# A change to a kernel

A Trainium2 kernel in Tile. Each change is traced through the code before it is run; then its result is given, and at the end why.

## The inputs

From the reference program:

~~~python
D_MODEL = 1024
BATCH = 1
SEQ = 256
DEPTH = 2
DEC_BATCH = 1
DEC_SEQ = 32
PAST_LEN = 256
CHUNK = 64
N_META = 16
WINDOW = 128
WINDOW_CHUNKS = WINDOW // CHUNK
SWA_CACHE = min(WINDOW, PAST_LEN)
ATTN_HEADS = 8
ATTN_KV_HEADS = 2
HEAD_DIM = 64
GROUP = ATTN_HEADS // ATTN_KV_HEADS
ATTN_SCALE = HEAD_DIM ** -0.5
RET_HEADS = 8
RET_DK = 64
RET_DV = 64
ATTN_WIDTH = ATTN_HEADS * HEAD_DIM
KV_WIDTH = ATTN_KV_HEADS * HEAD_DIM
RET_QK_WIDTH = RET_HEADS * RET_DK
RET_V_WIDTH = RET_HEADS * RET_DV
MIX_WIDTH = ATTN_WIDTH + RET_V_WIDTH
IN_WIDTH = ATTN_WIDTH + 2 * KV_WIDTH + 2 * RET_QK_WIDTH + 2 * RET_V_WIDTH
SPLIT_POINTS = (ATTN_WIDTH,
                ATTN_WIDTH + KV_WIDTH,
                ATTN_WIDTH + 2 * KV_WIDTH,
                ATTN_WIDTH + 2 * KV_WIDTH + RET_QK_WIDTH,
                ATTN_WIDTH + 2 * KV_WIDTH + 2 * RET_QK_WIDTH,
                ATTN_WIDTH + 2 * KV_WIDTH + 2 * RET_QK_WIDTH + RET_V_WIDTH)
D_FF = 2816
ROPE_BASE = 10000.0
def setup_inputs(seed: int = 0) -> dict:
    key = jax.random.key(seed)
    ks = jax.random.split(key, 20)
    def nrm(k, shape, scale):
        return scale * jax.random.normal(k, shape, jnp.float32)
    def gain(k, shape):
        return 1.0 + 0.1 * jax.random.normal(k, shape, jnp.float32)
    return {
        'x_prompt': nrm(ks[0], (BATCH, SEQ, D_MODEL), 1.0),
        'x_sample': nrm(ks[1], (DEC_BATCH, DEC_SEQ, D_MODEL), 1.0),
        'cache_swa_k': nrm(ks[2], (DEPTH, DEC_BATCH, SWA_CACHE, ATTN_KV_HEADS, HEAD_DIM), 1.0),
        'cache_swa_v': nrm(ks[3], (DEPTH, DEC_BATCH, SWA_CACHE, ATTN_KV_HEADS, HEAD_DIM), 1.0),
        'state_ret': nrm(ks[4], (DEPTH, DEC_BATCH, RET_HEADS, RET_DK, RET_DV), 1.0),
        'meta_tokens': nrm(ks[5], (N_META, D_MODEL), 1.0),
        'w_in': nrm(ks[6], (DEPTH, D_MODEL, IN_WIDTH), D_MODEL ** -0.5),
        'w_out': nrm(ks[7], (DEPTH, MIX_WIDTH, D_MODEL), MIX_WIDTH ** -0.5),
        'attn_sinks': nrm(ks[8], (DEPTH, ATTN_HEADS), 0.5),
        'ffn1_w_in': nrm(ks[9], (DEPTH, D_MODEL, 2 * D_FF), D_MODEL ** -0.5),
        'ffn1_w_out': nrm(ks[10], (DEPTH, D_FF, D_MODEL), D_FF ** -0.5),
        'ffn2_w_in': nrm(ks[11], (DEPTH, D_MODEL, 2 * D_FF), D_MODEL ** -0.5),
        'ffn2_w_out': nrm(ks[12], (DEPTH, D_FF, D_MODEL), D_FF ** -0.5),
        'norm_ffn1_pre': gain(ks[13], (DEPTH, D_MODEL)),
        'norm_ffn1_post': gain(ks[14], (DEPTH, D_MODEL)),
        'norm_mix_pre': gain(ks[15], (DEPTH, D_MODEL)),
        'norm_mix_post': gain(ks[16], (DEPTH, D_MODEL)),
        'norm_ffn2_pre': gain(ks[17], (DEPTH, D_MODEL)),
        'norm_ffn2_post': gain(ks[18], (DEPTH, D_MODEL)),
        'final_norm': gain(ks[19], (D_MODEL,)),
    }
def setup_inputs(seed=0):
    import zlib
    import numpy as np
    out = dict(_drawn_inputs(seed))
    spreads = {}
    factors = {'attn_sinks': 8.0}
    for name, (base, spread) in spreads.items():
        noise = np.random.default_rng([zlib.crc32(name.encode()), seed]).standard_normal(out[name].shape)
        drawn = base * np.exp(spread * noise) if base else spread * noise
        out[name] = __import__('jax').numpy.asarray(drawn.astype(out[name].dtype))
    for name, factor in factors.items():
        out[name] = (out[name] * factor).astype(out[name].dtype)
    return out
~~~

## The kernel

This version passes the check below. Parts that the changes do not touch are left out, as marked.

~~~python
from contextlib import ExitStack
import numpy as np
import concourse.bass as bass
import concourse.tile as tile
from concourse import mybir
from concourse._compat import with_exitstack
F32 = mybir.dt.float32
F32R = mybir.dt.float32r
ACTF = mybir.ActivationFunctionType
ALU = mybir.AluOpType
AXX = mybir.AxisListType.X
P = 128
DM = 1024
KD = DM // P
DEPTH = 2
NMETA = 16
SEQ = 256
DEC = 32
CH = 64
N = NMETA + SEQ + DEC
SA = NMETA + SEQ
DFF = 2816
KF = DFF // P
INW = 2816
H = 8
HD = 64
TEND = SEQ + CH
EPS = 1e-6
TT = ((0, 128), (128, 128), (256, 48))
C_RK, C_RQ, C_RV, C_Q, C_K, C_G = 1280, 768, 1792, 0, 512, 2304
WIN = {1: (0, 80), 2: (0, 144), 3: (16, 208), 4: (80, 272)}
VP = {"E": (0, 80), "F": (80, 144), "G": (16, 144), "I": (144, 272), "S": (272, 304)}
PIECES = {1: (("E", 80),), 2: (("E", 80), ("F", 64)), 3: (("G", 128), ("I", 64)), 4: (("F", 64), ("I", 128))}
BUFS = 10
AHEAD = 8
RAWS = 4
def shape_tables():
    pos = np.concatenate([np.arange(CH - NMETA, TEND), np.arange(DEC)]).astype(np.float64)
    f = 10000.0 ** (-np.arange(HD // 2, dtype=np.float64) / (HD // 2))
    fr = np.tile(f, 4)
# ... lines 41 to 49 left out
    same = ((key >= 256) & (key < SA) & (qi < SA)) | ((key >= SA) & (qi >= SA))
# ... lines 51 to 70 left out
def tile_hybrid_step(ctx, tc, I, O):
    nc = tc.nc
    PE, ACT, DVE, POOL, SP = nc.tensor, nc.scalar, nc.vector, nc.gpsimd, nc.sync
    const = ctx.enter_context(tc.tile_pool(name="const", bufs=1))
    wp = ctx.enter_context(tc.tile_pool(name="wp", bufs=1))
    ap = ctx.enter_context(tc.tile_pool(name="ap", bufs=1))
    ps = ctx.enter_context(tc.tile_pool(name="ps", bufs=8, space=bass.MemoryType.PSUM))
    ctx.enter_context(tc.manual_schedule())
    def bank():
        return ps.tile([P, 512], F32, tag="bk", name="bk")
    chunks = []
    def ch_ffn_in(w):
        v = w.rearrange("(k p) (s c) -> p k s c", p=P, s=2)
        for g in range(KF // 2):
            for kk in range(KD // 2):
                chunks.append((v[:, 2 * kk:2 * kk + 2, :, g * 256:(g + 1) * 256], dict(k=2, s=2)))
    def ch_cols(w, c0, nk):
        v = w.rearrange("(k p) c -> p k c", p=P)
        for kk in range(nk // 2):
            chunks.append((v[:, 2 * kk:2 * kk + 2, c0:c0 + 512], dict(k=2)))
    def ch_pair(w, c0):
        v = w.rearrange("(k p) c -> p k c", p=P)
        for kk in range(KD // 4):
            chunks.append((v[:, 4 * kk:4 * kk + 4, c0:c0 + 256], dict(k=4)))
    def ch_qkv(w):
        v = w[:, 0:1024].rearrange("(k p) (s c) -> p k s c", p=P, s=2)
        for kk in range(KD // 2):
            chunks.append((v[:, 2 * kk:2 * kk + 2, :, 0:256], dict(k=2, s=2)))
    for l in range(DEPTH):
        ch_ffn_in(I["ffn1_w_in"][l])
        ch_cols(I["ffn1_w_out"][l], 0, KF)
        ch_cols(I["ffn1_w_out"][l], 512, KF)
        ch_qkv(I["w_in"][l])
        for c0 in (C_Q + 256, C_RK, C_RQ, C_RV, C_RK + 256, C_RQ + 256, C_RV + 256, C_G, C_G + 256):
            ch_pair(I["w_in"][l], c0)
        ch_cols(I["w_out"][l], 0, KD)
        ch_cols(I["w_out"][l], 512, KD)
        ch_ffn_in(I["ffn2_w_in"][l])
        ch_cols(I["ffn2_w_out"][l], 0, KF)
        ch_cols(I["ffn2_w_out"][l], 512, KF)
    raws, split = {}, {}
    st = {"dma": 0, "split": 0, "use": 0, "free": 0, "cap": 1 << 30, "ramp": 0}
    def load_to(c):
        while st["dma"] < min(c, len(chunks)):
            src, dims = chunks[st["dma"]]
            r = wp.tile([P, 1024], F32, tag="raw", bufs=RAWS, name="raw")
            if "s" in dims:
                v = r.rearrange("p (k s c) -> p k s c", **dims)
                for s in range(2):
                    SP.dma_start(out=v[:, :, s], in_=src[:, :, s])
            else:
                SP.dma_start(out=r.rearrange("p (k c) -> p k c", **dims), in_=src)
            raws[st["dma"]] = r
            st["dma"] += 1
    def split_one():
# ... lines 126 to 128 left out
        hi = wp.tile([P, 512], F32R, tag="hi", bufs=BUFS, name="hi")
        lo = wp.tile([P, 512], F32R, tag="lo", bufs=BUFS, name="lo")
        ACT.activation(out=hi, in_=r, func=ACTF.Copy)
        DVE.tensor_tensor(out=lo, in0=r, in1=hi.bitcast(F32), op=ALU.subtract)
# ... lines 133 to 137 left out
    def advance(most=2):
        while most and st["split"] < min(st["free"] + AHEAD, 2 * len(chunks)) and st["split"] < st["cap"]:
            split_one()
            most -= 1
    def piece():
        i = st["use"]
        st["use"] += 1
        while st["split"] <= i:
            split_one()
        return split.pop(i)
# ... lines 148 to 150 left out
    A, R = threads["a"], threads["r"]
    def tick(ns):
        clock[0] += ns
        advance()
        while later and later[0][0] <= clock[0]:
            later.pop(0)[1]()
        for nm, q in threads.items():
            if q and clock[0] >= q[0][1]:
                q.pop(0)[0]()
    def flush():
        while later:
            later.pop(0)[1]()
        while threads["a"] or threads["r"]:
            for q in threads.values():
                if q:
                    q.pop(0)[0]()
    def mm3(out, w, c, xh, xl, first, last):
        hi, lo = w
        a, b = hi[:, c * P:(c + 1) * P], lo[:, c * P:(c + 1) * P]
        PE.matmul(out=out, lhsT=a, rhs=xh, start=first, stop=False)
        PE.matmul(out=out, lhsT=b, rhs=xh, start=False, stop=False)
        PE.matmul(out=out, lhsT=a, rhs=xl, start=False, stop=last)
    def group4(nk, xh, xl, n, order, done):
        bk = [bank() for _ in range(4)]
        for k in range(nk - 2):
            w = piece()
            for m in range(4):
                mm3(bk[m][:, :n], w, m, xh(k), xl(k), k == 0, False)
            st["free"] += 1
            tick(1550)
        ws = [piece() for _ in range(2)]
        for i, m in enumerate(order):
            for j in range(2):
                k = nk - 2 + j
                mm3(bk[m][:, :n], ws[j], m, xh(k), xl(k), k == 0, k == nk - 1)
            done(m, bk)
            if i == 3:
                st["free"] += 2
            tick(775)
        return bk
    def group2(xh, xl, n, done):
        bk = [bank() for _ in range(2)]
# ... lines 193 to 206 left out
    def cload(name, shape, eng=ACT):
        t = const.tile(shape, F32, name="c_" + name)
        eng.dma_start(out=t, in_=I[name])
        return t
    ident = cload("ident", [P, P])
    x = ap.tile([P, KD, N], F32, tag="x", name="x")
    gcol = const.tile([P, 96], F32, name="gcol")
    ones = const.tile([P, P], F32, name="ones")
    DVE.memset(ones, 1.0)
    epst = const.tile([P, 1], F32, name="epst")
    DVE.memset(epst, EPS)
    with tc.tile_pool(name="xin", bufs=1, reuse_waits="tile") as xin:
        xtok = [xin.tile([P, DM], F32, name=f"xt{t}") for t in range(3)]
        gr = xin.tile([16, P], F32, name="gr")
# ... lines 221 to 228 left out
        for _ in range(12):
            PE.matmul(out=warm[:, 0:P], lhsT=ones, rhs=ones, start=True, stop=True)
        def x_in(hf):
            for t, (t0, tn) in enumerate(TT):
                b = bank()
                for k in range(4):
                    PE.transpose(out=b[:, k * P:k * P + tn], in_=xtok[t][0:tn, (4 * hf + k) * P:(4 * hf + k + 1) * P],
                                 identity=ident[0:tn, 0:tn])
                src = b.rearrange("p (k t) -> p k t", k=4)[:, :, 0:tn]
                dst = x[:, 4 * hf:4 * hf + 4, t0:t0 + tn]
                if t == 1:
                    ACT.activation(out=dst, in_=src, func=ACTF.Copy)
                else:
                    DVE.tensor_copy(dst, src)
        x_in(0)
        gb = bank()
        PE.transpose(out=gb[:, 0:16], in_=gr, identity=ident[0:16, 0:16])
        DVE.tensor_copy(gcol[:, 0:16], gb[:, 0:16])
        split_one()
        x_in(1)
    def gain(i, l, k):
        c = 16 * i + 8 * l + k
        return gcol[:, c:c + 1]
    rot = const.tile([P, 2, N], F32, name="rot")
    kdec = const.tile([P, 4, H], F32, name="kdec")
    gqt = const.tile([P, 4, DEC], F32, name="gqt")
    fint = const.tile([P, 8], F32, name="fint")
    blk = const.tile([P, P], F32, name="blk")
    sinkp = const.tile([P, DEPTH, 4], F32, name="sinkp")
    sinks = const.tile([P, DEPTH, 2], F32, name="sinks")
    sinkm = const.tile([P, 2], F32, name="sinkm")
    nsinkp = const.tile([P, DEPTH, 4], F32, name="nsinkp")
    nsinks = const.tile([P, DEPTH, 2], F32, name="nsinks")
    nsinkm = const.tile([P, 2], F32, name="nsinkm")
    sk = I["attn_sinks"]
    def sink_ap(off, dims):
        return bass.AP(tensor=sk.tensor, offset=off, ap=dims)
    gr5 = const.tile([80, P], F32, name="gr5")
    def late_gains():
        gb = bank()
        PE.transpose(out=gb[:, 0:80], in_=gr5, identity=ident[0:80, 0:80])
        DVE.tensor_copy(gcol[:, 16:96], gb[:, 0:80])
        for i in (1, 5):
            DVE.tensor_scalar(out=gcol[:, 16 * i:16 * i + 16], in0=gcol[:, 16 * i:16 * i + 16], scalar1=0.5,
                              scalar2=None, op0=ALU.mult)
# ... lines 274 to 285 left out
                POOL.dma_start(out=O["sample_swa_" + nm][l, 0, 0:P - DEC], in_=I["cache_swa_" + nm][l, 0, DEC:P])
        for a, b in ((nsinkp, sinkp), (nsinks, sinks), (nsinkm[0:64], sinkm[0:64])):
            POOL.tensor_scalar(out=a, in0=b, scalar1=-1.0, scalar2=None, op0=ALU.mult)
    def new_act():
        return [ap.tile([P, 4, N], F32R, tag="act", bufs=4, name="act") for _ in range(4)]
    def act_hi(k, ua, pre):
        ACT.activation(out=ua[k // 4][:, k % 4, T0:], in_=x[:, k, T0:], func=ACTF.Copy, scale=gain(*pre, k))
    def act_lo(k, ua, pre):
        DVE.scalar_tensor_tensor(out=ua[2 + k // 4][:, k % 4, T0:], in0=x[:, k, T0:], scalar=gain(*pre, k),
                                 in1=ua[k // 4][:, k % 4, T0:].bitcast(F32), op0=ALU.mult, op1=ALU.subtract)
    def stat_sq(k, acc):
        sq = ap.tile([P, N], F32, tag="sq", bufs=2, name="sq")
        ACT.activation(out=sq[:, T0:], in_=x[:, k, T0:], func=ACTF.Square)
        if k == 0:
            POOL.tensor_copy(acc[:, T0:], sq[:, T0:])
        else:
            POOL.tensor_tensor(out=acc[:, T0:], in0=acc[:, T0:], in1=sq[:, T0:], op=ALU.add)
    def small(name, tag=None, bufs=1):
        return ap.tile([P, N], F32, tag=tag or name, bufs=bufs, name=name)
    def pre_norm(pre, prev):
        ua = new_act()
        acc = small("acc")
        rb = small("rb")
        for k in range(KD + 1):
            if k < KD:
                if prev:
                    prev.step(k)
                act_hi(k, ua, pre)
            if k:
                act_lo(k - 1, ua, pre)
                stat_sq(k - 1, acc)
            if prev is None:
                split_one()
        st["cap"] = st["use"] + 14
        def stats():
            b = bank()
            PE.matmul(out=b[:, T0:N], lhsT=ones, rhs=acc[:, T0:], start=True, stop=True)
            sd = small("sd")
            if prev is None:
                ACT.activation(out=sd[:, T0:], in_=b[:, T0:N], func=ACTF.Sqrt, scale=1.0 / DM, bias=epst)
            else:
                DVE.scalar_tensor_tensor(out=sd[:, T0:], in0=b[:, T0:N], scalar=1.0 / DM, in1=prev.se[:, T0:], op0=ALU.mult,
                                         op1=ALU.add)
                ACT.activation(out=sd[:, T0:], in_=sd[:, T0:], func=ACTF.Sqrt)
            DVE.reciprocal(out=rb[:, T0:], in_=sd[:, T0:])
            st["cap"] = 1 << 30
        return (lambda k: ua[k // 4][:, k % 4, T0:]), (lambda k: ua[2 + k // 4][:, k % 4, T0:]), rb, stats
    T0 = 0
    class Post:
        def __init__(self, post):
            self.post = post
            self.yg = ap.tile([P, 4, N], F32, tag="act", bufs=4, name="yg")
            self.acc = small("acc")
            self.b2 = None
            self.last = None
        def done0(self, m, bk):
            y = bk[m][:, :N - T0]
            sq = ap.tile([P, N], F32, tag="sq", bufs=2, name="sq")
            ACT.activation(out=sq[:, T0:], in_=y, func=ACTF.Square)
            DVE.tensor_scalar(out=self.yg[:, m, T0:], in0=y, scalar1=gain(*self.post, m), scalar2=None, op0=ALU.mult)
            if m == 0:
                POOL.tensor_copy(self.acc[:, T0:], sq[:, T0:])
            else:
                POOL.tensor_tensor(out=self.acc[:, T0:], in0=self.acc[:, T0:], in1=sq[:, T0:], op=ALU.add)
        def done1(self, m, bk):
            self.bk = bk
            y = bk[m][:, :N - T0]
            sq = ap.tile([P, N], F32, tag="sq", bufs=2, name="sq")
            ACT.activation(out=sq[:, T0:], in_=y, func=ACTF.Square)
            if m < 3:
                DVE.tensor_tensor(out=self.acc[:, T0:], in0=self.acc[:, T0:], in1=sq[:, T0:], op=ALU.add)
            else:
                self.last = sq
        def finish(self):
            b = bank()
            PE.matmul(out=b[:, T0:N], lhsT=ones, rhs=self.acc[:, T0:], start=True, stop=False)
            PE.matmul(out=b[:, T0:N], lhsT=ones, rhs=self.last[:, T0:], start=False, stop=True)
            s = small("s")
            se = small("se")
            ACT.activation(out=s[:, T0:], in_=b[:, T0:N], func=ACTF.Sqrt, scale=1.0 / DM, bias=epst)
            self.s, self.se = s, se
        def step(self, k):
            if k == 0:
                for j in range(4, KD):
                    POOL.tensor_tensor(out=x[:, j, T0:], in0=x[:, j, T0:], in1=self.s[:, T0:], op=ALU.mult)
            if k < 4:
                DVE.tensor_tensor(out=x[:, k, T0:], in0=x[:, k, T0:], in1=self.s[:, T0:], op=ALU.mult)
            if k < 4:
                DVE.tensor_tensor(out=x[:, k, T0:], in0=x[:, k, T0:], in1=self.yg[:, k, T0:], op=ALU.add)
            else:
                DVE.scalar_tensor_tensor(out=x[:, k, T0:], in0=self.bk[k - 4][:, :N - T0], scalar=gain(*self.post, k),
                                         in1=x[:, k, T0:], op0=ALU.mult, op1=ALU.add)
            if k == KD - 1:
                ACT.activation(out=self.se[:, T0:], in_=self.s[:, T0:], func=ACTF.Square, scale=EPS ** 0.5)
        def unscale(self):
            rs = small("rs")
            DVE.reciprocal(out=rs[:, T0:], in_=self.s[:, T0:])
            for k in range(KD):
                POOL.tensor_tensor(out=x[:, k, T0:], in0=x[:, k, T0:], in1=rs[:, T0:], op=ALU.mult)
    def ffn(pre, post, prev, last=False):
        xh, xl, rb, stats = pre_norm(pre, prev)
        n = N - T0
        with tc.tile_pool(name="ffn", bufs=1, reuse_waits="tile") as fp:
            hh = [fp.tile([P, N], F32R, name=f"hh{j}") for j in range(KF)]
            hl = [fp.tile([P, N], F32R, name=f"hl{j}") for j in range(KF)]
# ... lines 391 to 393 left out
            def pair(g, j, bk):
                a = 2 * g + j
                tg = fp.tile([P, N], F32, tag="tg", bufs=2, name="tg")
                sg = fp.tile([P, N], F32, tag="sg", bufs=2, name="sg")
                tu = fp.tile([P, N], F32, tag="tu", bufs=2, name="tu")
                DVE.tensor_tensor(out=tg[:, T0:], in0=bk[j][:, :n], in1=rb[:, T0:], op=ALU.mult)
                ACT.activation(out=sg[:, T0:], in_=tg[:, T0:], func=ACTF.Silu)
                DVE.tensor_tensor(out=tu[:, T0:], in0=bk[2 + j][:, :n], in1=rb[:, T0:], op=ALU.mult)
                DVE.tensor_tensor(out=tu[:, T0:], in0=tu[:, T0:], in1=sg[:, T0:], op=ALU.mult)
                ACT.activation(out=hh[a][:, T0:], in_=tu[:, T0:], func=ACTF.Copy)
                DVE.tensor_tensor(out=hl[a][:, T0:], in0=tu[:, T0:], in1=hh[a][:, T0:].bitcast(F32), op=ALU.subtract)
            def done(g):
                def f(m, bk):
                    if g and m >= 2:
                        pair(g, m - 2, bk)
                return f
# ... lines 410 to 436 left out
    class Final:
        TN = 96
        def start(self, fp):
            self.fp = fp
            self.gf = fp.tile([P, DM], F32, name="gf")
            SP.dma_start(out=self.gf, in_=bass.AP(tensor=I["final_norm"].tensor, offset=0, ap=[[0, P], [1, DM]]))
            self.xt = fp.tile([P, 3, DM], F32, name="xtm")
            self.xg = fp.tile([P, 3, DM], F32, name="xgm")
            self.sq = fp.tile([P, DM], F32, name="sqm")
            self.sm = fp.tile([P, 5, 4], F32, name="smm")
            self.tb = {}
        def tok(self, t):
            return slice(NMETA + self.TN * t, NMETA + self.TN * t + self.TN)
        def x_in(self, t, hf):
            b = bank()
            for k in range(4):
                PE.transpose(out=b[0:self.TN, k * P:(k + 1) * P], in_=x[:, 4 * hf + k, self.tok(t)], identity=ident)
            ACT.activation(out=self.xt[0:self.TN, t, hf * 512:hf * 512 + 512], in_=b[0:self.TN], func=ACTF.Copy)
        def y_in(self):
            for t in range(3):
                self.tb[t, 0] = bank()
                for k in range(4):
                    PE.transpose(out=self.tb[t, 0][0:self.TN, k * P:(k + 1) * P], in_=self.p.yg[:, k, self.tok(t)],
                                 identity=ident)
            self.yg2 = ap.tile([P, 4, N], F32, tag="act", bufs=4, name="yg2")
        def tr(self, m):
            for t in range(3):
                if m == 0:
                    self.tb[t, 1] = bank()
                PE.transpose(out=self.tb[t, 1][0:self.TN, m * P:(m + 1) * P], in_=self.yg2[:, m, self.tok(t)], identity=ident)
        def done1(self, m, bk):
            y = bk[m][:, :N - T0]
            DVE.tensor_scalar(out=self.yg2[:, m, T0:], in0=y, scalar1=gain(*self.p.post, 4 + m), scalar2=None, op0=ALU.mult)
            self.p.done1(m, bk)
            if m:
                self.tr(m - 1)
        def finish(self):
            n, sm, p = self.TN, self.sm, self.p
            sb = bank()
            for i, a in enumerate((p.acc, p.last)):
                for t in range(3):
                    PE.matmul(out=sb[0:n, 4 * i + t:4 * i + t + 1], lhsT=a[:, self.tok(t)], rhs=ones[:, 0:1], start=True,
                              stop=True)
            self.tr(3)
            v, s, q, w, r2 = (sm[0:n, i, 0:3] for i in range(5))
            DVE.tensor_copy(s, sb[0:n, 0:3])
            DVE.tensor_tensor(out=v, in0=sb[0:n, 4:7], in1=s, op=ALU.add)
            ACT.activation(out=v, in_=v, func=ACTF.Sqrt, scale=1.0 / DM, bias=epst[0:n])
            DVE.reciprocal(out=v, in_=v)
            for t in range(3):
                for hf in range(2):
                    xs = self.xt[0:n, t, hf * 512:hf * 512 + 512]
                    DVE.scalar_tensor_tensor(out=xs, in0=self.tb[t, hf][0:n], scalar=v[:, t:t + 1], in1=xs, op0=ALU.mult,
                                             op1=ALU.add)
                xt = self.xt[0:n, t]
                ACT.activation(out=self.sq[0:n], in_=xt, func=ACTF.Square, accum_out=w[:, t:t + 1])
                ACT.activation(out=r2[:, t:t + 1], in_=w[:, t:t + 1], func=ACTF.Sqrt, scale=1.0 / DM, bias=epst[0:n])
                if t == 1:
                    POOL.tensor_tensor(out=self.xg[0:n, t], in0=xt, in1=self.gf[0:n], op=ALU.mult)
            for t in range(3):
                xt, xg = self.xt[0:n, t], self.xg[0:n, t]
                DVE.reciprocal(out=r2[:, t:t + 1], in_=r2[:, t:t + 1])
                if t == 1:
                    ACT.activation(out=xg, in_=xg, func=ACTF.Copy, scale=r2[:, t:t + 1])
                else:
                    DVE.scalar_tensor_tensor(out=xg, in0=xt, scalar=r2[:, t:t + 1], in1=self.gf[0:n], op0=ALU.mult,
# ... lines 503 to 510 left out
    def mixer(l, prev):
        nonlocal T0
        lastl = l == DEPTH - 1
        xh, xl, rb, stats = pre_norm((2, l), prev)
        with tc.tile_pool(name="mix", bufs=1, reuse_waits="tile") as mp:
            def tl(name, shape, dt=F32, tag=None, bufs=1):
                return mp.tile(shape, dt, tag=tag or name, bufs=bufs, name=name)
# ... lines 518 to 533 left out
            if not lastl:
                qm = tl("qm", [P, 2, 2, 2, NMETA])
                POOL.memset(qm, 0.0)
            at = [tl(f"at{i}", [P, 496]) for i in range(3)]
            for a in at:
                POOL.memset(a[:, SA:N], 0.0)
            kr = tl("kr", [P, 4, N])
            vt = tl("vt", [P, 3, 4 * P])
            qg = tl("qg", [P, 4, 2, DEC])
            cr = tl("cr", [P, 2, N])
            kd = tl("kd", [P, 2, N])
            kc = tl("kc", [P, 2, P])
            vpc = {nm: tl("vp" + nm, [P, P]) for nm in VP}
            mh = [tl("mh0", [P, 4, N], F32R), None]
            ml = [tl("ml0", [P, 4, N], F32R), None]
            stt = tl("stt", [P, 2, 4, HD])
            ia = nsinkp[:, l], nsinks[:, l]
            sinkP, sinkS = sinkp[:, l], sinks[:, l]
            def rot_tables():
                POOL.tensor_tensor(out=cr, in0=rot, in1=rb.rearrange("p (o t) -> p o t", o=1).to_broadcast([P, 2, N]),
                                  op=ALU.mult)
            def rotate(bk, i, dst):
# ... lines 556 to 562 left out
                for q in range(4):
                    o = q ^ 1
                    SP.dma_start(out=t3[32 * q:32 * q + 32], in_=t2[32 * o:32 * o + 32])
                def add():
                    if dst is kr:
                        POOL.tensor_tensor(out=kr[:, 2 * i:2 * i + 2], in0=t1, in1=t3, op=ALU.add)
                    else:
                        for par in range(2):
                            s = slice(64 * par, 64 * par + 64)
                            POOL.tensor_tensor(out=qr[s, 2 * i:2 * i + 2, par], in0=t1[s], in1=t3[s], op=ALU.add)
                return add
            held = {}
            def done_rot(i, dst):
                def f(m, bk):
                    if m == 1:
                        later.append((clock[0] + 3100, rotate(bk, i, dst)))
                return f
            def k_state(p):
                c = {}
                def tr():
                    b = bank()
                    for t, o in enumerate((0, P, N - P)):
                        PE.transpose(out=b[:, t * P:(t + 1) * P], in_=kr[:, p, o:o + P], identity=ident)
                    k2 = tl("k2", [P, 4, P])
                    c["k2"] = k2
                    v4 = lambda a: a.rearrange("p t (h d) -> p t h d", h=2)
                    src = b[:, 0:3 * P].rearrange("p (t c) -> p t c", t=3)
                    def kx(i0, i1):
                        return kdec[:, i0:i1, 2 * p:2 * p + 2].rearrange("p t (h o) -> p t h o", o=1).to_broadcast(
                            [P, i1 - i0, 2, HD])
                    DVE.tensor_tensor(out=v4(k2[:, 0:3]), in0=v4(src), in1=kx(0, 3), op=ALU.mult)
                    DVE.tensor_tensor(out=v4(k2[:, 3:4]), in0=v4(src[:, 2:3]), in1=kx(3, 4), op=ALU.mult)
                def mm():
                    b = bank()
                    k2 = c["k2"]
                    for t in range(3):
                        PE.matmul(out=b[:, 0:P], lhsT=k2[:, t], rhs=vt[:, t, p * P:(p + 1) * P], start=t == 0, stop=t == 2)
                    PE.matmul(out=b[:, P:2 * P], lhsT=k2[:, 3], rhs=vt[:, 2, p * P:(p + 1) * P], start=True, stop=True)
                    for par in range(2):
                        s = slice(64 * par, 64 * par + 64)
                        DVE.tensor_copy(stt[s, 0, p], b[s, 64 * par:64 * par + 64])
                        DVE.scalar_tensor_tensor(out=stt[s, 1, p], in0=s0[s, p], scalar=fint[s, 4 + p:5 + p],
                                                 in1=b[s, P + 64 * par:P + 64 * par + 64], op0=ALU.mult, op1=ALU.add)
# ... lines 606 to 625 left out
                    def tr():
                        b = bank()
                        for t, o in enumerate((0, P, N - P)):
                            PE.transpose(out=b[:, t * P:(t + 1) * P], in_=zr[:, o:o + P], identity=ident)
                        ACT.activation(out=vt[:, :, p * P:(p + 1) * P],
                                       in_=b[:, 0:3 * P].rearrange("p (t c) -> p t c", t=3), func=ACTF.Copy)
# ... lines 632 to 635 left out
            def ret_scores(h):
                p, par = divmod(h, 2)
                b = bank()
                q = qr[:, p, par]
                PE.matmul(out=b[:, 0:SA], lhsT=kr[:, p, 0:P], rhs=q[:, 0:SA], start=True, stop=True)
                PE.matmul(out=b[:, SA:320], lhsT=kr[:, p, N - P:N], rhs=q[:, 256:N], start=True, stop=True)
                PE.matmul(out=b[:, 320:464], lhsT=kr[:, p, P:2 * P], rhs=q[:, P:SA], start=True, stop=True)
                a = at[h % 3]
                DVE.tensor_tensor(out=a[:, 0:SA], in0=b[:, 0:SA], in1=dec[:, h, 48:320], op=ALU.mult)
                DVE.tensor_tensor(out=a[:, N:496], in0=b[:, SA:464], in1=dec[:, h, 0:192], op=ALU.mult)
# ... lines 646 to 661 left out
                def g():
                    pr = slice(2 * i, 2 * i + 2)
                    DVE.tensor_tensor(out=qg[:, pr], in0=qr[:, pr, :, SA:N],
                                      in1=gqt[:, pr].rearrange("p q (o t) -> p q o t", o=1).to_broadcast([P, 2, 2, DEC]),
                                      op=ALU.mult)
                    ret_scores(4 * i)
# ... lines 668 to 681 left out
            def norm_sq(p):
                nsq[p] = ap.tile([P, N], F32, tag="sq", bufs=2, name="sq")
                ACT.activation(out=nsq[p], in_=osb[:, p], func=ACTF.Square)
            def norm(p):
                o, sq = osb[:, p], nsq.pop(p)
                b = bank()
                PE.matmul(out=b[:, 0:N], lhsT=blk, rhs=sq, start=True, stop=True)
                sd = tl("gsd", [P, N], bufs=2)
                ACT.activation(out=sd, in_=b[:, 0:N], func=ACTF.Sqrt, scale=1.0 / HD, bias=epst)
                DVE.reciprocal(out=sd, in_=sd)
                POOL.tensor_tensor(out=o, in0=o, in1=sd, op=ALU.mult)
            def done_kv(m, bk):
                if m == 0:
                    y = bk[0]
                    zk = tl("zk", [P, N])
                    DVE.tensor_tensor(out=zk, in0=y[:, :N], in1=rb, op=ALU.mult)
                    for g in range(2):
                        s = slice(64 * g, 64 * g + 64)
                        DVE.tensor_tensor(out=kd[s, g], in0=y[s, :N], in1=rb[s], op=ALU.mult)
                        o = slice(64 - 64 * g, 128 - 64 * g)
                        SP.dma_start(out=kd[o, g], in_=kd[s, g])
                    def tr():
                        b = bank()
                        PE.transpose(out=b[:, 0:P], in_=zk[:, 144:272], identity=ident)
                        PE.transpose(out=b[0:DEC, P:2 * P], in_=zk[:, SA:N], identity=ident)
                        for g in range(2):
                            PE.transpose(out=b[:, (2 + g) * P:(3 + g) * P], in_=ck[:, g].rearrange("p a d -> p (a d)"),
                                         identity=ident)
                        kt = tl("kt", [P, 2, P])
                        ACT.activation(out=kt[:, 0], in_=b[:, 0:P], func=ACTF.Copy)
                        ACT.activation(out=kt[0:DEC, 1], in_=b[0:DEC, P:2 * P], func=ACTF.Copy)
                        ACT.activation(out=kc, in_=b[:, 2 * P:4 * P].rearrange("p (g c) -> p g c", g=2), func=ACTF.Copy)
                        POOL.dma_start(out=O["prompt_swa_k"][l, 0].rearrange("t g d -> t (g d)"), in_=kt[:, 0])
                        POOL.dma_start(out=O["sample_swa_k"][l, 0, P - DEC:P].rearrange("t g d -> t (g d)"), in_=kt[0:DEC, 1])
                    A.append((tr, clock[0] + 4600))
                else:
                    zv = tl("zv", [P, N])
                    DVE.tensor_tensor(out=zv, in0=bk[1][:, :N], in1=rb, op=ALU.mult)
                    def tr():
                        b = bank()
                        b2 = bank()
                        dsts = [(b if i < 4 else b2)[0:e - a, (i % 4) * P:(i % 4 + 1) * P]
                                for i, (a, e) in enumerate(VP.values())]
                        for (a, e), dst in zip(VP.values(), dsts):
                            PE.transpose(out=dst, in_=zv[:, a:e], identity=ident)
                        for i, (nm, dst) in enumerate(zip(VP, dsts)):
                            a, e = VP[nm]
                            ACT.activation(out=vpc[nm][0:e - a], in_=dst, func=ACTF.Copy)
                        POOL.dma_start(out=O["prompt_swa_v"][l, 0].rearrange("t g d -> t (g d)"), in_=vpc["I"])
                        POOL.dma_start(out=O["sample_swa_v"][l, 0, P - DEC:P].rearrange("t g d -> t (g d)"), in_=vpc["S"][0:DEC])
                    A.append((tr, clock[0] + 5400))
            def done_q(g):
                def f(m, bk):
                    y = bk[m]
                    for par in range(2):
                        s = slice(64 * par, 64 * par + 64)
                        DVE.tensor_tensor(out=qb[s, g, m, :, par], in0=y[s, NMETA:SA].rearrange("p (c t) -> p c t", c=4),
                                          in1=rb[s, NMETA:SA].rearrange("p (c t) -> p c t", c=4), op=ALU.mult)
                        DVE.tensor_tensor(out=qs[s, g, par, m], in0=y[s, SA:N], in1=rb[s, SA:N], op=ALU.mult)
                        if qm is not None:
                            DVE.tensor_tensor(out=qm[s, g, par, m], in0=y[s, 0:NMETA], in1=rb[s, 0:NMETA], op=ALU.mult)
                    if m == 1:
                        queue_attn(g)
# ... lines 745 to 757 left out
                def norm():
                    DVE.tensor_tensor(out=dn, in0=dn, in1=es, op=ALU.add)
                    DVE.reciprocal(out=rd, in_=dn)
                    ACT.activation(out=pt[r, 0, 0:nk], in_=pt[r, 0, 0:nk], func=ACTF.Copy, scale=rd[:, 0:1])
                    DVE.tensor_scalar(out=pt[r, 1, 0:nk], in0=pt[r, 1, 0:nk], scalar1=rd[:, 1:2], scalar2=None, op0=ALU.mult)
                return pt, norm
            def attn_unit(g, c, obk):
# ... lines 765 to 767 left out
                def scores():
                    b = bank()
                    v = b.rearrange("p (j n) -> p j n", j=2)
                    for j in range(2):
                        PE.matmul(out=v[:, j, 0:nk], lhsT=qb[:, g, j, c - 1].rearrange("p a t -> p (a t)"), rhs=kd[:, g, k0:k1],
                                  start=True, stop=True)
                    e["pt"], e["norm"] = softmax(v[:, :, 0:nk], P, nk, 2, sinkP[:, 2 * g:2 * g + 2], ia[0][:, 2 * g:2 * g + 2])
                def trans():
# ... lines 776 to 783 left out
                    for i, (nm, n) in enumerate(PIECES[c]):
# ... lines 785 to 787 left out
                        else:
                            ACT.activation(out=pT[0:n, i], in_=src, func=ACTF.Copy)
                    e["pT"] = pT
                def pv():
                    if c == 1:
                        obk.append(bank())
                    ob = obk[0].rearrange("p (j t) -> p j t", j=2)
                    np_ = len(PIECES[c])
# ... lines 796 to 798 left out
                                      lhsT=vpc[nm][0:n, g * HD:g * HD + HD],
                                      rhs=e["pT"][0:n, i, :, 64 * par:64 * par + 64], start=i == 0, stop=i == np_ - 1)
                    if c == 4:
                        dh, dl = mh[0][:, 2 * g:2 * g + 2, NMETA:SA], ml[0][:, 2 * g:2 * g + 2, NMETA:SA]
                        ACT.activation(out=dh, in_=ob, func=ACTF.Copy)
                        DVE.tensor_tensor(out=dl, in0=ob, in1=dh.bitcast(F32), op=ALU.subtract)
                return scores, trans, pv, lambda: e["norm"]()
            def side_unit(q, n, t0, sink, nsink, meta):
                e = {}
                rows = 4 * n
                nk = NMETA if meta else P + DEC
                def scores():
                    b = bank()
                    v = b.rearrange("p (g n) -> p g n", g=2)
                    for g in range(2):
                        w = q[:, g].rearrange("p a b t -> p (a b t)")
                        if meta:
                            PE.matmul(out=v[0:rows, g, 0:nk], lhsT=w, rhs=kd[:, g, 0:NMETA], start=True, stop=True)
                        else:
                            PE.matmul(out=v[0:rows, g, 0:P], lhsT=w, rhs=kc[:, g], start=True, stop=True)
                            PE.matmul(out=v[0:rows, g, P:nk], lhsT=w, rhs=kd[:, g, SA:N], start=True, stop=True)
                    e["pt"], e["norm"] = softmax(v[0:rows, :, 0:nk], rows, nk, 2, sink, nsink)
                def trans():
                    b = bank()
                    pT = tl("pT", [P, 2, 2, P], bufs=2)
                    pcs = ((0, NMETA),) if meta else ((0, P), (P, DEC))
                    for i, (o, m) in enumerate(pcs):
                        for g in range(2):
                            PE.transpose(out=b[0:m, (2 * i + g) * P:(2 * i + g) * P + rows], in_=e["pt"][0:rows, g, o:o + m],
                                         identity=ident[0:rows, 0:rows])
                    for i, (o, m) in enumerate(pcs):
                        DVE.tensor_copy(pT[0:m, i, :, 0:rows],
                                        b[0:m, 2 * i * P:(2 * i + 2) * P].rearrange("p (g t) -> p g t", g=2)[:, :, 0:rows])
                    e["pT"], e["pcs"] = pT, pcs
                def pv():
                    ob = bank()[:, 0:4 * n].rearrange("p (j t) -> p j t", j=4)
                    pcs = e["pcs"]
                    for g in range(2):
# ... lines 837 to 840 left out
                                          lhsT=src[0:m, g * HD:g * HD + HD],
                                          rhs=e["pT"][0:m, i, g, 2 * n * par:2 * n * par + 2 * n], start=i == 0,
                                          stop=i == len(pcs) - 1)
                    dh, dl = mh[0][:, :, t0:t0 + n], ml[0][:, :, t0:t0 + n]
                    ACT.activation(out=dh, in_=ob, func=ACTF.Copy)
                    DVE.tensor_tensor(out=dl, in0=ob, in1=dh.bitcast(F32), op=ALU.subtract)
                return scores, trans, pv, lambda: e["norm"]()
            def queue_attn(g):
                obk = []
                us = [attn_unit(g, c, obk) for c in (1, 2, 3, 4)]
                if g == 1:
                    us.append(side_unit(qs, DEC, SA, sinkS, ia[1], False))
                    if qm is not None:
                        us.append(side_unit(qm, NMETA, 0, sinkm[0:64], nsinkm[0:64], True))
                n = len(us)
                t = clock[0] + (3000 if g else 13000)
                for i in range(n + 3):
                    if i < n:
                        A.append((lambda i=i: (us[i][0](), us[i - 1][3]() if i else None), t))
                    elif i == n:
                        us[n - 1][3]() if False else A.append((us[n - 1][3], t))
# ... lines 862 to 866 left out
            def done_g(i):
                def f(m, bk):
                    if m == 0:
                        zgs.append(tl("zg", [P, 2, N], tag="t1", bufs=2))
                    DVE.tensor_tensor(out=zgs[i][:, m, T0:], in0=bk[m][:, :N - T0], in1=rb[:, T0:], op=ALU.mult)
                return f
            def gate_out():
                mh[1] = ap.tile([P, 4, N], F32R, tag="act", bufs=4, name="act")
                ml[1] = ap.tile([P, 4, N], F32R, tag="act", bufs=4, name="act")
                for p in range(4):
                    zg, o = zgs[p // 2][:, p % 2, T0:], osb[:, p, T0:]
                    ACT.activation(out=zg, in_=zg, func=ACTF.Silu)
                    DVE.tensor_tensor(out=o, in0=o, in1=zg, op=ALU.mult)
                    ACT.activation(out=mh[1][:, p, T0:], in_=o, func=ACTF.Copy)
                    DVE.tensor_tensor(out=ml[1][:, p, T0:], in0=o, in1=mh[1][:, p, T0:].bitcast(F32), op=ALU.subtract)
            first = group4(KD, xh, xl, N, (2, 3, 0, 1), lambda m, bk: None)
            stats()
            done_kv(0, first[2:])
            done_kv(1, first[2:])
# ... lines 886 to 897 left out
            if lastl:
                T0 = NMETA
            n = N - T0
            group2(xh, xl, n, done_g(0))
            group2(xh, xl, n, done_g(1))
            flush()
            gate_out()
            p = Post((3, l))
            ox, lx = (lambda k: mh[k // 4][:, k % 4, T0:]), (lambda k: ml[k // 4][:, k % 4, T0:])
            group4(KD, ox, lx, n, range(4), p.done0)
            ACT.preload_act_table(ACTF.Sqrt)
            group4(KD, ox, lx, n, range(4), p.done1)
            p.finish()
        return p
    prev = None
    for l in range(DEPTH):
# ... lines 914 to 916 left out
_INS = ["x_prompt", "x_sample", "cache_swa_k", "cache_swa_v", "state_ret", "meta_tokens", "w_in", "w_out", "attn_sinks",
        "ffn1_w_in", "ffn1_w_out", "ffn2_w_in", "ffn2_w_out", "norm_ffn1_pre", "norm_ffn1_post", "norm_mix_pre",
        "norm_mix_post", "norm_ffn2_pre", "norm_ffn2_post", "final_norm"]
_OUTS = [("y_prompt", (1, 256, 1024)), ("y_sample", (1, 32, 1024)), ("prompt_swa_k", (2, 1, 128, 2, 64)),
         ("prompt_swa_v", (2, 1, 128, 2, 64)), ("prompt_ret", (2, 1, 8, 64, 64)), ("sample_swa_k", (2, 1, 128, 2, 64)),
         ("sample_swa_v", (2, 1, 128, 2, 64)), ("sample_ret", (2, 1, 8, 64, 64))]
def kernel(**inputs):
# ... lines 924 to 927 left out
    arrays, I, O = {}, {}, {}
    given = {name: np.ascontiguousarray(inputs[name]) for name in _INS}
    given.update(shape_tables())
    for name, a in given.items():
        arrays[f"in_{name}_dram"] = a
        I[name] = nc.dram_tensor(f"in_{name}_dram", a.shape, mybir.dt.from_np(a.dtype), kind="ExternalInput").ap()
    for i, (name, shape) in enumerate(_OUTS):
        O[name] = nc.dram_tensor(f"out_{i}_dram", shape, F32, kind="ExternalOutput").ap()
# ... lines 936 to 940 left out
~~~

## The check

Each version is built for the chip and then run in the instruction-level simulator with its race detector on. The run must end, and the outputs must be finite and agree with the reference within bounds. A version can fail by a data race, a semaphore race, a deadlock, NaN or inf, wrong values, a read of memory that it has not written, or a refusal by the build. The simulator fills memory that was never written with NaN and refuses most reads of bytes that still belong to an earlier tile. Tile gives a tile its slot at its first write; tiles of one tag take their slots in the order in which the code first writes them, while other ready work may be reordered; a deadlock over slots is found when the kernel is built.

## Change 1, to the kernel above

~~~diff
--- before.py
+++ after.py
@@ -98,16 +98,16 @@
             chunks.append((v[:, 2 * kk:2 * kk + 2, :, 0:256], dict(k=2, s=2)))
     for l in range(DEPTH):
         ch_ffn_in(I["ffn1_w_in"][l])
+        ch_cols(I["ffn1_w_out"][l], 512, KF)
         ch_cols(I["ffn1_w_out"][l], 0, KF)
-        ch_cols(I["ffn1_w_out"][l], 512, KF)
         ch_qkv(I["w_in"][l])
         for c0 in (C_Q + 256, C_RK, C_RQ, C_RV, C_RK + 256, C_RQ + 256, C_RV + 256, C_G, C_G + 256):
             ch_pair(I["w_in"][l], c0)
+        ch_cols(I["w_out"][l], 512, KD)
         ch_cols(I["w_out"][l], 0, KD)
-        ch_cols(I["w_out"][l], 512, KD)
         ch_ffn_in(I["ffn2_w_in"][l])
+        ch_cols(I["ffn2_w_out"][l], 512, KF)
         ch_cols(I["ffn2_w_out"][l], 0, KF)
-        ch_cols(I["ffn2_w_out"][l], 512, KF)
     raws, split = {}, {}
     st = {"dma": 0, "split": 0, "use": 0, "free": 0, "cap": 1 << 30, "ramp": 0}
     def load_to(c):
@@ -342,7 +342,7 @@
             y = bk[m][:, :N - T0]
             sq = ap.tile([P, N], F32, tag="sq", bufs=2, name="sq")
             ACT.activation(out=sq[:, T0:], in_=y, func=ACTF.Square)
-            DVE.tensor_scalar(out=self.yg[:, m, T0:], in0=y, scalar1=gain(*self.post, m), scalar2=None, op0=ALU.mult)
+            DVE.tensor_scalar(out=self.yg[:, m, T0:], in0=y, scalar1=gain(*self.post, 4 + m), scalar2=None, op0=ALU.mult)
             if m == 0:
                 POOL.tensor_copy(self.acc[:, T0:], sq[:, T0:])
             else:
@@ -370,11 +370,10 @@
                     POOL.tensor_tensor(out=x[:, j, T0:], in0=x[:, j, T0:], in1=self.s[:, T0:], op=ALU.mult)
             if k < 4:
                 DVE.tensor_tensor(out=x[:, k, T0:], in0=x[:, k, T0:], in1=self.s[:, T0:], op=ALU.mult)
-            if k < 4:
-                DVE.tensor_tensor(out=x[:, k, T0:], in0=x[:, k, T0:], in1=self.yg[:, k, T0:], op=ALU.add)
+                DVE.scalar_tensor_tensor(out=x[:, k, T0:], in0=self.bk[k][:, :N - T0], scalar=gain(*self.post, k),
+                                         in1=x[:, k, T0:], op0=ALU.mult, op1=ALU.add)
             else:
-                DVE.scalar_tensor_tensor(out=x[:, k, T0:], in0=self.bk[k - 4][:, :N - T0], scalar=gain(*self.post, k),
-                                         in1=x[:, k, T0:], op0=ALU.mult, op1=ALU.add)
+                DVE.tensor_tensor(out=x[:, k, T0:], in0=x[:, k, T0:], in1=self.yg[:, k - 4, T0:], op=ALU.add)
             if k == KD - 1:
                 ACT.activation(out=self.se[:, T0:], in_=self.s[:, T0:], func=ACTF.Square, scale=EPS ** 0.5)
         def unscale(self):
@@ -454,19 +453,19 @@
             ACT.activation(out=self.xt[0:self.TN, t, hf * 512:hf * 512 + 512], in_=b[0:self.TN], func=ACTF.Copy)
         def y_in(self):
             for t in range(3):
-                self.tb[t, 0] = bank()
+                self.tb[t, 1] = bank()
                 for k in range(4):
-                    PE.transpose(out=self.tb[t, 0][0:self.TN, k * P:(k + 1) * P], in_=self.p.yg[:, k, self.tok(t)],
+                    PE.transpose(out=self.tb[t, 1][0:self.TN, k * P:(k + 1) * P], in_=self.p.yg[:, k, self.tok(t)],
                                  identity=ident)
             self.yg2 = ap.tile([P, 4, N], F32, tag="act", bufs=4, name="yg2")
         def tr(self, m):
             for t in range(3):
                 if m == 0:
-                    self.tb[t, 1] = bank()
-                PE.transpose(out=self.tb[t, 1][0:self.TN, m * P:(m + 1) * P], in_=self.yg2[:, m, self.tok(t)], identity=ident)
+                    self.tb[t, 0] = bank()
+                PE.transpose(out=self.tb[t, 0][0:self.TN, m * P:(m + 1) * P], in_=self.yg2[:, m, self.tok(t)], identity=ident)
         def done1(self, m, bk):
             y = bk[m][:, :N - T0]
-            DVE.tensor_scalar(out=self.yg2[:, m, T0:], in0=y, scalar1=gain(*self.p.post, 4 + m), scalar2=None, op0=ALU.mult)
+            DVE.tensor_scalar(out=self.yg2[:, m, T0:], in0=y, scalar1=gain(*self.p.post, m), scalar2=None, op0=ALU.mult)
             self.p.done1(m, bk)
             if m:
                 self.tr(m - 1)
@@ -484,7 +483,7 @@
             ACT.activation(out=v, in_=v, func=ACTF.Sqrt, scale=1.0 / DM, bias=epst[0:n])
             DVE.reciprocal(out=v, in_=v)
             for t in range(3):
-                for hf in range(2):
+                for hf in (1, 0):
                     xs = self.xt[0:n, t, hf * 512:hf * 512 + 512]
                     DVE.scalar_tensor_tensor(out=xs, in0=self.tb[t, hf][0:n], scalar=v[:, t:t + 1], in1=xs, op0=ALU.mult,
                                              op1=ALU.add)
~~~

### Trace

1. The hunks, in order.
 - Chunk list: `ffn1_w_out`, `w_out` and `ffn2_w_out` now queue columns 512..1023 before 0..511. Chunk sizes and the `raw`, `hi`, `lo` tags stay.
 - `Post.done0`: the gain index of the `yg` write becomes `4 + m` (tag `act`, 4 slots).
 - `Post.step`: k = 0..3 now read the PSUM banks `self.bk[k]`; k = 4..7 now read `self.yg[:, k - 4]`.
 - `Final.y_in`: the `yg` transposes go to `tb[t, 1]` instead of `tb[t, 0]`.
 - `Final.tr`: the `yg2` transposes go to `tb[t, 0]`.
 - `Final.done1`: the gain index becomes `m`.
 - `Final.finish`: `hf` runs 1, 0.

2. Chunk order against consumer. `ch_cols(w, 512, nk)` slices `c0:c0 + 512`, so the first output group4 multiplies by columns 512..1023, and bank m holds feature block 4+m. In the mixer that group gets `p.done0` and the next gets `p.done1`. The chunk counts are unchanged (11 per half for nk = 22, 4 for nk = 8), so `st["use"]` still lines up with the list. The ffn's own calls are partly left out; the shared class `Post` and the matching chunk swap are what is printed.

3. Do gains and blocks agree? `done0` with m = 0 scales block 4 by `gain(post, 4)` into `yg[:, 0]`; `step(4)` adds `yg[:, 0]` to `x[:, 4]`. For m = 3, block 7 meets `step(7)`, `yg[:, 3]`. `done1` keeps `self.bk`; `step(0)` uses bank 0, block 0, `gain(post, 0)`, and `step(3)` uses bank 3. The indices agree, and `acc` plus `last` still sum all eight squares, since the order of blocks does not alter that sum.

4. Is `x` multiplied by `s` before each add? For k < 4 the DVE multiply directly precedes the fused add. For k >= 4 the POOL loop at k == 0 multiplies `x[:, 4..7]`, and the DVE add reads that result, a dependency Tile tracks. The new DVE operands are legal: the fused op has one PSUM input and one SBUF input, and the Trainium skill allows one PSUM tensor input per VectorE instruction. The k >= 4 add has two SBUF inputs, both starting at partition 0, so there is no quadrant mismatch.

5. The final stage. `y_in` allocates three banks and `tr(0)` three more, exactly as before with the second index exchanged. `done1` scales block m by `gain(post, m)` into `yg2`, whose transposes land in `tb[t, 0]`, and `finish` adds `tb[t, hf]` to columns `hf * 512`. hf = 1 carries blocks 4..7 from `yg`, hf = 0 carries blocks 0..3 from `yg2`. Every `tb` key is written before `finish` reads it. This stage is consistent on the printed lines; the order of its calls is left out.

6. PSUM lifetime in `step`. The four `self.bk` banks were last read at k = 4..7 and are now last read at k = 0..3, so they are released earlier. `stats` takes one bank afterwards and the next group4 takes four. Pressure falls here, so no new bank wait arises.

7. The moved read of `yg` lengthens its life. Does its slot come back in time? `yg` has `tag="act", bufs=4`, and `new_act()` makes four more tiles of that tag. In `pre_norm`, `prev.step(k)` runs inside the loop that first writes those four:
 - trip k = 0: `step(0)`, then `act_hi(0)` writes `ua[0]` for the first time;
 - trip k = 1: `step(1)`, `act_hi(1)`, `act_lo(0)` first writes `ua[2]`;
 - trip k = 4: `step(4)`, `act_hi(4)` first writes `ua[1]` (4 // 4 = 1), `act_lo(3)`;
 - trip k = 5: `step(5)`, `act_hi(5)`, `act_lo(4)` first writes `ua[3]` (2 + 4 // 4 = 3);
 - trips k = 6 and 7: `step(6)`, `step(7)`.

8. Count the slots. At entry after a mixer, the earlier `ua` tiles and `mh[1]`, `ml[1]` were last read by PE in matmuls already issued, so their slots come free. `yg` holds one of the four. `ua[0]`, `ua[2]` and `ua[1]` take the other three in trips 0, 1 and 4. None of those can be released inside the loop, because the following group4 reads them through `xh` and `xl`. The first write of `ua[3]` in trip 5 therefore needs the slot of `yg`.

9. When is `yg` released? Before the change its last reader was `step(3)`, in trip 3, ahead of the `ua[3]` write. After the change its readers are the DVE adds of `step(4)` to `step(7)`:
 `DVE.tensor_tensor(out=x[:, k, T0:], in0=x[:, k, T0:], in1=self.yg[:, k - 4, T0:], op=ALU.add)`
 In trip 5 the DVE stream reaches `act_lo(4)`, a `DVE.scalar_tensor_tensor` into `ua[3]`, with the adds of `step(6)` and `step(7)` still behind it. The write waits for a release that those two adds must precede, and they sit later in the same queue. With code order kept on VectorE, as `tc.manual_schedule()` does in this kernel, the engine cannot pass the waiting instruction. This is a cycle on one engine.

10. Could the order in the stream be altered to break it? The adds of steps 6 and 7 do not depend on `act_lo(4)`, so a scheduler free to move ready work could issue them first. The kernel, however, enters `tc.manual_schedule()`, and its hand-placed `tick`, `later` and thread queues rely on code order per engine. With code order kept, nothing breaks the cycle. Whether the builder still moves the adds is not shown, so some doubt stays.

11. Does any caller avoid it? With `prev` None there is no `yg`, so the very first `pre_norm` is safe. `mixer(l, prev)` and the ffn path hand a `Post` on, and `mixer` ends in `return p`. The first `pre_norm` with a `Post` as `prev` already meets the condition; the outer calls themselves are left out.

12. Weighing. Values, gains, banks and final indices are consistent. The one fault is five simultaneous claims on the four `act` slots, with `act_lo(4)` ahead of the adds that would free one. It would be found at the build as a slot deadlock. The forecast is a deadlock, with the remaining chance resting on the builder reordering the DVE adds.

Verdict before the run: it deadlocks (chance of passing: 20 in 100).

### Result

The version deadlocked.

~~~text
DeadlockException: Deadlock detected!
Tile act_2915 (needed by I-2954, InstTensorScalarPtr from kernel.py::294) is waiting for a slot of tag 'act' (without tag= or offset=, a tile's tag is its name) of pool 'ap' (bufs=4); all of that tag's slots are held by act_2912, act_2913, act_2914, yg_2115.
Tile raw_3052 (needed by I-3053, InstDMACopy from kernel.py::122) is waiting for a slot of tag 'raw' (without tag= or offset=, a tile's tag is its name) of pool 'wp' (bufs=4); all of that tag's slots are held by raw_2790, raw_2824, raw_2858, raw_2903.
If the tiles on a line above must be live at the same time, raise bufs= for their tag or give some of them another tag.
  line 935, in kernel: with _tile.TileContext(nc) as tc:
~~~

## Trying a fix

Steps 7 to 9 found it: `act_2915` is `ua[3]`, first written by `act_lo(4)` at line 294; `act_2912` to `act_2914` and `yg_2115` hold the four slots. Both remaining `yg` adds follow that write. The `raw_3052` line is likely a consequence. All four adds must precede trip 5.

~~~diff
--- before.py
+++ after.py
@@ -373,6 +373,5 @@
                 DVE.scalar_tensor_tensor(out=x[:, k, T0:], in0=self.bk[k][:, :N - T0], scalar=gain(*self.post, k),
                                          in1=x[:, k, T0:], op0=ALU.mult, op1=ALU.add)
-            else:
-                DVE.tensor_tensor(out=x[:, k, T0:], in0=x[:, k, T0:], in1=self.yg[:, k - 4, T0:], op=ALU.add)
+                DVE.tensor_tensor(out=x[:, 4 + k, T0:], in0=x[:, 4 + k, T0:], in1=self.yg[:, k, T0:], op=ALU.add)
             if k == KD - 1:
                 ACT.activation(out=self.se[:, T0:], in_=self.s[:, T0:], func=ACTF.Square, scale=EPS ** 0.5)
~~~

Steps 0 to 3 now add `yg[:, k]` to block 4+k, so `yg` has its last read in trip 3, before `ua[3]` is written in trip 5. Each add waits for a POOL multiply queued at k == 0, which depends on no later DVE work. Values and slot counts stay. A left-out caller of `step`, or a second fault in the left-out calls of the ffn or the final stage, is the remaining risk; it looks small. Chance of passing: 90 in 100.

The patched version passed the check.

The run confirms that moving the `yg` adds into steps 0 to 3 cures the deadlock for the check; the patched version was not run on a chip. The change's swap of halves stays. Given up is the spread of those adds over steps 4 to 7. "All four adds must precede trip 5" is too strong: `step(5)` in trip 5 still precedes `act_lo(4)`, so an add there would serve.

## Why change 1 failed

Tiles of one tag share its `bufs` slots, and a slot passes to a new tile at that tile's first write, after the old tile's last read. With code order kept on VectorE, as in this kernel under `tc.manual_schedule()`, that read must therefore stand ahead of the write. Before the change, `step(3)` made the last read of `yg`, two trips before the write that needed its slot.

On a chip. The build stops while the instructions are being ordered, so no program exists and nothing reaches a chip.

The trace in hindsight. The forecast of a deadlock was right. Steps 7 to 9 decided it, and they hold. Step 10 left open whether the builder might move the two late adds ahead; the result settles that it did not here. Step 11 rested partly on left-out lines for the ffn path that hands a `Post` on, step 2 on the unprinted ffn calls, and step 5 on an order of calls that was not seen. The pass of the patched version, which keeps the swapped halves and gain indices, agrees with steps 2 to 5 on values.

To carry over. When a change moves the last read of a tile later, list the first writes of every other tile of its tag in code order, and find the write that needs its slot. Where code order per engine is kept, as under `tc.manual_schedule()`: if the read is on the same engine, it must stand ahead of that write; if it is on another engine, neither it nor anything it waits for may depend on that write or on work queued behind it. The rule rests on tags sharing `bufs` slots and, in this case, on `tc.manual_schedule()` keeping code order on VectorE.
